# A change to a kernel

A Trainium2 kernel in Tile for eight cores. Each change is traced through the code before it is run; then its result is given, and at the end why.

## The inputs

From the reference program:

~~~python
D_MODEL = 1024
BATCH = 1
SEQ = 512
DEPTH = 1
N_POOL_GROUPS = 4
POOL_GROUP_DIM = 128
POOL_WIDTH = N_POOL_GROUPS * POOL_GROUP_DIM
POOL_WINDOWS = (2, 4, 8, 16)
ATT_HEADS = 4
ATT_QK_DIM = 64
ATT_V_DIM = 2 * ATT_QK_DIM
ATT_QK_WIDTH = ATT_HEADS * 2 * ATT_QK_DIM
ATT_WIDTH = ATT_HEADS * ATT_V_DIM
Q_BLOCK = 128
REC_HEADS = 4
REC_K_DIM = 128
REC_V_DIM = 128
REC_K_WIDTH = REC_HEADS * REC_K_DIM
REC_WIDTH = REC_HEADS * REC_V_DIM
REC_CHUNK = 64
N_BRANCHES = 3
FFN_HIDDEN = ((math.ceil(8 * D_MODEL / 3) + 255) // 256) * 256
NORM_EPS = 1e-6
IN_SIZES = (
    POOL_WIDTH,
    ATT_QK_WIDTH, ATT_QK_WIDTH, ATT_WIDTH,
    REC_K_WIDTH, REC_K_WIDTH, REC_K_WIDTH,
    REC_WIDTH, REC_WIDTH,
    N_BRANCHES * D_MODEL,
)
IN_COLS = (POOL_WIDTH + 2 * ATT_QK_WIDTH + ATT_WIDTH + 3 * REC_K_WIDTH
           + 2 * REC_WIDTH + N_BRANCHES * D_MODEL)
kernel_name = "hybrid_pool_diffattn_hgrn2_encoder"
_drawn_inputs = setup_float32
def setup_float32(seed: int = 0) -> dict:
    key = jax.random.key(0)
    ks = jax.random.split(key, 21)
    f32 = jnp.float32
    nrm = lambda k, shape: jax.random.normal(k, shape, f32)
    return {
        "x": nrm(ks[0], (BATCH, SEQ, D_MODEL)),
        "norm1_g": 1.0 + 0.02 * nrm(ks[1], (DEPTH, D_MODEL)),
        "w_in": nrm(ks[2], (DEPTH, D_MODEL, IN_COLS)) * D_MODEL ** -0.5,
        "pool_w": nrm(ks[3], (DEPTH, N_POOL_GROUPS, POOL_GROUP_DIM, POOL_GROUP_DIM)) * POOL_GROUP_DIM ** -0.5,
        "pool_scale": 1.0 + 0.1 * nrm(ks[4], (DEPTH, POOL_WIDTH)),
        "lam_q1": 0.1 * nrm(ks[5], (DEPTH, ATT_QK_DIM)),
        "lam_k1": 0.1 * nrm(ks[6], (DEPTH, ATT_QK_DIM)),
        "lam_q2": 0.1 * nrm(ks[7], (DEPTH, ATT_QK_DIM)),
        "lam_k2": 0.1 * nrm(ks[8], (DEPTH, ATT_QK_DIM)),
        "diff_norm_g": 1.0 + 0.02 * nrm(ks[9], (DEPTH, ATT_V_DIM)),
        "hgrn_lb": 0.5 * nrm(ks[10], (2, DEPTH, REC_K_WIDTH)),
        "hgrn_norm_g": 1.0 + 0.02 * nrm(ks[11], (DEPTH, REC_V_DIM)),
        "w_up_pool": nrm(ks[12], (DEPTH, POOL_WIDTH, D_MODEL)) * POOL_WIDTH ** -0.5,
        "w_up_attn": nrm(ks[13], (DEPTH, ATT_WIDTH, D_MODEL)) * ATT_WIDTH ** -0.5,
        "w_up_rec": nrm(ks[14], (DEPTH, REC_WIDTH, D_MODEL)) * REC_WIDTH ** -0.5,
        "w_out": nrm(ks[15], (DEPTH, D_MODEL, D_MODEL)) * D_MODEL ** -0.5,
        "norm2_g": 1.0 + 0.02 * nrm(ks[16], (DEPTH, D_MODEL)),
        "w_ffn_in": nrm(ks[17], (DEPTH, D_MODEL, 2 * FFN_HIDDEN)) * D_MODEL ** -0.5,
        "w_ffn_out": nrm(ks[18], (DEPTH, FFN_HIDDEN, D_MODEL)) * FFN_HIDDEN ** -0.5,
        "final_norm_g": 1.0 + 0.02 * nrm(ks[19], (D_MODEL,)),
    }
def setup_float32(seed=0):
    import zlib
    import numpy as np
    out = dict(_drawn_inputs(seed))
    spreads = {}
    factors = {'lam_q1': 64.0,
     'lam_k2': 3.634,
     'diff_norm_g': 6.507,
     'hgrn_norm_g': 22.987,
     'norm2_g': 4.542,
     'final_norm_g': 8.061,
     'pool_scale': 3.42}
    for name, (base, spread) in spreads.items():
        noise = np.random.default_rng([zlib.crc32(name.encode()), seed]).standard_normal(out[name].shape)
        drawn = base * np.exp(spread * noise) if base else spread * noise
        out[name] = __import__('jax').numpy.asarray(drawn.astype(out[name].dtype))
    for name, factor in factors.items():
        out[name] = (out[name] * factor).astype(out[name].dtype)
    return out
def setup_inputs():
    return {k: jnp.asarray(v).astype(jnp.bfloat16) for k, v in setup_float32(0).items()}
~~~

## The kernel

This version passes the check below. Parts that the changes do not touch are left out, as marked.

~~~python
import ml_dtypes
import numpy as np
from concourse import mybir
import concourse.bass as bass
A = mybir.AluOpType
AF = mybir.ActivationFunctionType
AX = mybir.AxisListType
BF = mybir.dt.bfloat16
F32 = mybir.dt.float32
U16 = mybir.dt.uint16
ds = bass.ds
NOSYNC = mybir.DependencyInfo(mybir.DependencyClass.NoSync, mybir.DependencyReason.DATA)
EPS = 1e-6
LEVELS = (1, 2, 4, 8, 16)
def input_shard_spec():
    return {}
def _bf(a):
    return np.ascontiguousarray(np.asarray(a, dtype=np.float32).astype(ml_dtypes.bfloat16))
def _tables():
    eye = np.eye(128, dtype=np.float32)
    q = np.arange(128)[:, None]
    toep = np.abs(q - (np.arange(896)[None, :] - 384)) - 256.0
# ... lines 23 to 48 left out
    mod16 = (np.arange(128)[:, None] // 4 == np.arange(128)[None, :] // 4).astype(np.float32)
    shared = np.concatenate([eye, np.ones((128, 128)), mdiag, z], axis=1)
    return _bf(percore), _bf(shared), masks.reshape(128, -1), mod16
def kernel(tc, ins, outs):
    nc = tc.nc
    V, S, G, T, Y = nc.vector, nc.scalar, nc.gpsimd, nc.tensor, nc.sync
    out = outs[0][0]
    GROUPS = [list(range(8))]
# ... lines 57 to 61 left out
    NSH = shared_np.shape[1]
    x = ins["x"][0]
    w_in = ins["w_in"][0].rearrange("(k p) c -> p k c", p=128)
    w_ffi = ins["w_ffn_in"][0].rearrange("(k p) c -> p k c", p=128)
    pid = Y.partition_id()
    sd = Y.snap(pid % 2)
    hd = Y.snap(pid // 2)
    with tc.sbuf_pool(name="sb", bufs=1) as sb, tc.psum_pool(name="ps", bufs=1) as pp:
        def ST(name, shape, d=BF, **k):
            return sb.tile(shape, d, name=name, **k)
        def PT(tag, bufs, shape=(128, 512), d=F32):
            return pp.tile(list(shape), d, name=tag, tag=tag, bufs=bufs)
        act_prev, act_cur, act_set = [], [], []
        def act(*a, **k):
            i = S.activation(*a, **k)
            for p in act_set:
                tc.add_manual_dep(i.ins, p.ins.name, NOSYNC, reason="table phase")
            act_cur.append(i)
            return i
        def table(name):
            p = S.preload_act_table_set(name)
            for i in act_cur or act_set:
                tc.add_manual_dep(p.ins, i.ins.name, NOSYNC, reason="table phase")
            act_cur.clear()
            act_set[:] = [p]
        tp = lambda shape=(128, 512), d=F32: PT("tp", 2, shape, d)
        mm = lambda shape=(128, 512), d=F32: PT("mm", 3, shape, d)
        rc = lambda shape=(128, 512), d=F32: PT("rc", 2, shape, d)
        shr = ST("shr", [128, NSH])
        vec = ST("vec", [19, 128])
# ... lines 92 to 95 left out
        S.dma_start(out=shr[:, 0:256], in_=shared_d[:, 0:256])
        S.dma_start(out=vec[0:8, :], in_=ins["norm1_g"][0].rearrange("(k p) -> k p", p=128))
        Y.dma_start(out=pcr[:, 0:128], in_=percore_d[ds(pid, 1), :, 0:128].rearrange("a p c -> (a p) c"))
        ident, ones, mdiag = shr[:, 0:128], shr[:, 128:256], shr[:, 256:384]
# ... lines 100 to 107 left out
        w_gt = ST("w_gt", [128, 8, 384])
        Y.dma_start(out=w_f[:], in_=w_in[:, :, ds(2560 + sd * 512 + hd * 128, 128)])
        Y.dma_start(out=w_q[:], in_=w_in[:, :, ds(2048 + hd * 128, 128)])
        Y.dma_start(out=shr[:, 256:NSH], in_=shared_d[:, 256:NSH])
        masks = ST("masks", [128, len(LEVELS), 128], U16)
        Y.dma_start(out=masks[:].rearrange("p l c -> p (l c)"), in_=masks_d[:, :])
        Y.dma_start(out=w_qk[:, :, 0:64], in_=w_in[:, :, ds(512 + pid * 64, 64)])
        Y.dma_start(out=w_qk[:, :, 64:128], in_=w_in[:, :, ds(1024 + pid * 64, 64)])
        Y.dma_start(out=pcr[:, 128:1664], in_=percore_d[ds(pid, 1), :, 128:1664].rearrange("a p c -> (a p) c"))
        Y.dma_start(out=w_viu[:, :, 0:128], in_=w_in[:, :, ds(1536 + hd * 128, 128)])
        Y.dma_start(out=vec[8:16, :], in_=ins["norm2_g"][0].rearrange("(k p) -> k p", p=128))
        Y.dma_start(out=w_viu[:, :, 128:256], in_=w_in[:, :, ds(3584 + hd * 128, 128)])
        Y.dma_start(out=vec[17:18, :], in_=ins["diff_norm_g"][0:1, :])
        Y.dma_start(out=vec[18:19, :], in_=ins["hgrn_norm_g"][0:1, :])
        Y.dma_start(out=w_viu[:, :, 256:320], in_=w_in[:, :, ds(pid * 64, 64)])
        lamv = ST("lamv", [128, 4, 64])
        def lam(n):
            k = ("lam_q1", "lam_k1", "lam_q2", "lam_k2")[n]
            Y.dma_start(out=lamv[:, n, :], in_=ins[k][0:1, :].broadcast_to([128, 64]))
        lam(0)
        Y.dma_start(out=w_g[:], in_=w_in[:, :, ds(4096 + hd * 128, 128)])
        lam(1)
        pw = ST("pw", [64, 128])
        x_own = ST("x_own", [64, 1024])
        mod16 = ST("mod16", [128, 128], F32)
        gfin = ST("gfin", [128, 256])
        w_up = ST("w_up", [128, 3, 4, 1024])
        small = {
            0: lambda: (Y.dma_start(out=pw[:], in_=ins["pool_w"][0].rearrange("g c d -> (g c) d")[ds(pid * 64, 64), :]),
                        Y.dma_start(out=vec[16:17, :], in_=ins["pool_scale"][0:1, ds(hd * 128, 128)])),
            1: lambda: (lam(2), lam(3)),
            2: lambda: Y.dma_start(out=x_own[0:32, :], in_=x[ds(pid * 32, 32), :]),
        }
        for n in (1, 0, 2):
            Y.dma_start(out=w_gt[:, :, 128 * n:128 * n + 128], in_=w_in[:, :, ds(4608 + n * 1024 + pid * 128, 128)])
            small[n]()
        small = {
            1: lambda: Y.dma_start(out=x_own[32:64, :], in_=x[ds(480 - pid * 32, 32), :]),
            0: lambda: Y.dma_start(out=mod16[:], in_=mod16_d[:, :]),
# ... lines 147 to 151 left out
        w_out = ST("w_out", [128, 8, 1024])
        w_fi = ST("w_fi", [128, 8, 704])
        w_fo = ST("w_fo", [128, 3, 1024])
        wo_r = ins["w_out"][0].rearrange("(k p) c -> p k c", p=128)
        wfo_d = ins["w_ffn_out"][0]
        def load_out(qs, rcv):
            for q in qs:
                G.tensor_copy(w_out[0:1, 2 * q, 0:1], rcv[0:1, 0, 0:1])
            for q in qs:
                Y.dma_start(out=w_out[:, 2 * q:2 * q + 2], in_=wo_r[:, 2 * q:2 * q + 2, :])
        def load_fi(n, rcv):
            G.tensor_copy(w_fi[0:1, 4 * n, 0::352], rcv[0:1, 0, 0:2])
            Y.dma_start(out=w_fi[:, 4 * n:4 * n + 4, 0:352], in_=w_ffi[:, 4 * n:4 * n + 4, ds(pid * 352, 352)])
            Y.dma_start(out=w_fi[:, 4 * n:4 * n + 4, 352:704], in_=w_ffi[:, 4 * n:4 * n + 4, ds(2816 + pid * 352, 352)])
        def load_fo(rcv):
            G.tensor_copy(w_fo[0:1, 0::2, 0:1], rcv[0:1, 0:2, 0:1])
            Y.dma_start(out=w_fo[:, 0:2, :], in_=wfo_d[ds(pid * 352, 256), :].rearrange("(k p) c -> p k c", p=128))
            Y.dma_start(out=w_fo[0:96, 2, :], in_=wfo_d[ds(pid * 352 + 256, 96), :])
# ... lines 170 to 172 left out
        G.memset(epsc[:], EPS)
        att = ST("att", [128, 4, 128])
        V.memset(att[:], 0.0)
        snd_g = [ST(f"snd_g{i}", [128, 8, 64]) for i in range(3)]
        rcv_g = [ST(f"rcv_g{i}", [128, 8, 64]) for i in range(3)]
        snd_a = ST("snd_a", [128, 8, 64])
        rcv_a = ST("rcv_a", [128, 8, 64])
        snd_b = ST("snd_b", [128, 8, 96])
        rcv_b = ST("rcv_b", [128, 8, 96])
        snd_c = ST("snd_c", [128, 8, 64])
        rcv_c = ST("rcv_c", [128, 8, 64])
        h2s = [ST(f"h2s{i}", [128, 256]) for i in range(2)]
        h2r = [ST(f"h2r{i}", [128, 8, 256]) for i in range(2)]
        fr = [ST(f"fr{i}", [128, 1024]) for i in range(4)]
        os_ = [ST(f"os{i}", [128, 256]) for i in range(2)]
        or_ = [ST(f"or{i}", [128, 8, 256]) for i in range(2)]
        shared_outs = [t[:] for t in (*rcv_g, rcv_a, rcv_b, rcv_c, *h2r, *fr, *or_)]
        with tc.collective(replica_groups=GROUPS, shared_outs=shared_outs, sems=17) as cc:
            sems = list(cc.sems)
            def send(dst, src, **k):
                dst, src = (t if isinstance(t, bass.AP) else t[:] for t in (dst, src))
                sem = sems.pop(0)
                inc = cc.remote_dma_broadcast_einops(dst, src, remote_sem=sem, **k)
                cc.wait_inc(sem, inc, acquire=[dst])
# ... lines 197 to 199 left out
            def warm(n, after=None, ps=None):
                for _ in range(n):
                    i = T.matmul((ps or pwm)[:], wz[:, 0:128], wz[:], start=True, stop=True)
                    if after is not None:
                        tc.add_manual_dep(i.ins, after.ins.name, NOSYNC, reason="PE order")
                return i
# ... lines 206 to 214 left out
            def sq_a(i):
                act(junk[:, 0:512], xt[i][:, 0:512], AF.Square, scale=1.0 / 32, accum_out=sa[i][:])
            def sq_v(i):
                V.tensor_tensor_reduce(junkf[:, 0:512], xt[i][:, 512:1024], xt[i][:, 512:1024], 1.0 / 1024, EPS,
                                       A.mult, A.add, ss[i][:])
            def add(i):
                V.tensor_tensor(ss[i][:], ss[i][:], sa[i][:], op=A.add)
                G.tensor_tensor(rs[i][:], ss[i][:], mhalf[:], op=A.pow)
            def scale(i, e):
                if e is V:
                    V.tensor_scalar(xt[i][:], xt[i][:], rs[i][:], None, op0=A.mult)
                else:
                    S.mul(xt[i][:], xt[i][:], rs[i][:])
            KG = ((0, 1, 2, 3), (4,), (5, 6, 7))
            def trans(i):
                pr_, ii = i // 2, i % 2
                for n, ks in enumerate(KG):
                    if ii == 0:
                        mk = mm if n == 2 else (tp, rc)[pr_]
                        pts[pr_, n] = mk((128, len(ks), 256), BF)
                    for k in ks:
                        T.transpose(pts[pr_, n][:, k - ks[0], 128 * ii:128 * ii + 128],
                                    xt[i][:, k * 128:k * 128 + 128], perm)
            def evac(pr_, kg, e):
                o = hT[:, kg, 256 * pr_:256 * pr_ + 256]
                n = 0 if kg < 4 else 1 if kg == 4 else 2
                p = pts[pr_, n][:, kg - KG[n][0]]
                if e is V:
                    V.tensor_scalar(o, p, g1[:, kg:kg + 1], None, op0=A.mult)
                else:
                    S.mul(o, p, g1[:, kg:kg + 1])
            ET = mybir.EngineType
# ... lines 247 to 284 left out
            def follow(a, b):
                tc.add_manual_dep(a.ins, b.ins.name, NOSYNC, reason="PE order")
            def proj(ps, w, cols, pos=slice(0, 512), after=None):
                for k in (0, 5, 1, 6, 2, 7, 3, 4):
                    i = T.matmul(ps, w[:, k, cols], hT[:, k, pos], start=(k == 0), stop=(k == 4))
                    if after is not None:
                        follow(i, after)
                return i
            def slots(dst, lo, width):
                d = dst[:, :, lo:lo + width]
                return (d[:, :, 0:32], slice(0, 256)), (d[:, ::-1, 32:64], slice(256, 512))
# ... lines 296 to 298 left out
            K = ST("K", [128, 512])
            Q = ST("Q", [128, 512])
# ... lines 301 to 309 left out
            def compact(kt, qt):
                ps = rc((128, 128))
                for b in range(16):
                    j, q = b // 4, b % 4
                    T.matmul(ps[32 * q:32 * q + 32, 32 * j:32 * j + 32], kt[:, 32 * b:32 * b + 32],
                             qt[:, 32 * b:32 * b + 32], start=True, stop=True, tile_position=(0, 32 * q))
                return ps
            def viu_mm(i, ks):
                if i not in vps:
                    vps[i] = PT("pz", 1, (128, 320))
                for k in ks:
                    T.matmul(vps[i][:], hT[:, k, 128 * i:128 * i + 128], w_viu[:, k, :], start=(k == 0), stop=(k == 7))
                if 7 in ks:
                    S.copy(viu[:, i, :], vps[i][:])
            def score(i):
                sps[i] = mm()
                T.matmul(sps[i][:], qT[:, 128 * i:128 * i + 128], kT[:], start=True, stop=True)
            def softmax(i):
                ps = sps[i]
                nmx = ST(f"nmx{i}", [128, 1], F32)
                V.tensor_tensor_reduce(ps[:], ps[:], toep[:, 384 - 128 * i:896 - 128 * i], -1.0, 3.0e38,
                                       A.add, A.min, nmx[:])
                pes[i] = ST(f"pe{i}", [128, 512])
                rts[i] = ST(f"l{i}", [128, 1], F32)
                act(pes[i][:], ps[:], AF.Exp, bias=nmx[:], scale=-1.0, accum_out=rts[i][:])
            def normal(i):
                r = ST(f"r{i}", [128, 1], F32)
                V.reciprocal(r[:], rts[i][:])
                V.tensor_scalar(pes[i][:], pes[i][:], r[:], None, op0=A.mult)
            def ptrans(i, e):
                pt = tp((128, 4, 128), BF)
                for k in range(4):
                    T.transpose(pt[:, k], pes[i][:, 128 * k:128 * k + 128], ident)
                e(pT[:, :, 128 * i:128 * i + 128], pt[:])
            def level(m):
                n = 512 // m
                if m <= 16:
                    ps = compact(K, Q)
                elif m == 32:
                    ps = rc((128, 128))
                    for i in range(8):
                        q, j = 2 * (i % 2), i // 2
                        T.matmul(ps[32 * q:32 * q + 32, 32 * j:32 * j + 32], K[:, 64 * i:64 * i + 32],
                                 Q[:, 64 * i + 32:64 * i + 64], start=True, stop=True, tile_position=(0, 32 * q))
                elif m == 64:
                    ps = rc((64, 4, 64))
                    for j in range(4):
                        T.matmul(ps[:, j], K[:, 128 * j:128 * j + 64], Q[:, 128 * j + 64:128 * j + 128],
                                 start=True, stop=True)
                elif m == 128:
                    ps = rc((128, 2, 128))
                    for j in range(2):
                        T.matmul(ps[:, j], K[:, 256 * j:256 * j + 128], Q[:, 256 * j + 128:256 * j + 256],
                                 start=True, stop=True)
                else:
                    ps = rc((128, 2, 256))
                    for j in range(2):
                        T.matmul(ps[:, j], K[:, 128 * j:128 * j + 128], Q[:, 256:512], start=True, stop=True)
                if m < 256:
                    qv = Q[:].rearrange("p (n h m) -> p n h m", h=2, m=m)[:, :, 1]
                    kv = K[:].rearrange("p (n h m) -> p n h m", h=2, m=m)[:, :, 0]
                    tv = tots[m][:].rearrange("p (n h) -> p n h", h=2)
                    G.tensor_tensor(kv, kv, tv[:, :, 1].unsqueeze(2).broadcast_to([128, n // 2, m]), op=A.mult)
                    V.tensor_tensor(qv, qv, tv[:, :, 0].unsqueeze(2).broadcast_to([128, n // 2, m]), op=A.mult)
                if m <= 16:
                    V.copy_predicated(comp[:], masks[:, LEVELS.index(m), :], ps[:])
                elif m == 32:
                    for q in range(4):
                        S.copy(att[32 * q:32 * q + 32, :, 32 * q:32 * q + 32],
                               comp[32 * q:32 * q + 32, :].rearrange("p (j t) -> p j t", t=32))
                    for q in (0, 2):
                        S.copy(att[32 * q:32 * q + 32, :, 32 * q + 32:32 * q + 64],
                               ps[32 * q:32 * q + 32, :].rearrange("p (j t) -> p j t", t=32))
                elif m == 64:
                    S.copy(att[0:64, :, 64:128], ps[:])
                elif m == 128:
                    S.copy(a2[:], ps[:])
                else:
                    S.copy(a4[:], ps[:])
            def total(m):
                tv = tots[m][:].rearrange("p (n h) -> p n h", h=2)
                tots[2 * m] = ST(f"tot{m}", [128, 256 // m], F32)
                V.tensor_tensor(tots[2 * m][:], tv[:, :, 0], tv[:, :, 1], op=A.mult)
            with tc.manual_schedule(engines={ET.PE, ET.Activation, ET.DVE}):
# ... lines 394 to 419 left out
                viu_mm(0, range(5, 8))
                score(0)
                level(4)
                softmax(0)
                score(1)
                viu_mm(1, range(0, 4))
                level(8)
                softmax(1)
                score(2)
                viu_mm(1, range(4, 8))
                level(16)
                softmax(2)
                score(3)
                viu_mm(2, range(0, 4))
                normal(0)
                level(32)
                softmax(3)
                viu_mm(2, range(4, 8))
                ptrans(0, V.tensor_copy)
                level(64)
                normal(1)
                normal(2)
                viu_mm(3, range(0, 4))
                ptrans(1, V.tensor_copy)
                level(128)
                normal(3)
                viu_mm(3, range(4, 8))
                ptrans(2, S.copy)
                level(256)
                ptrans(3, V.tensor_copy)
                lp = ST("lp", [128, 2, 64], F32)
# ... lines 451 to 453 left out
            def gate_mm(n, ps, ks=(0, 5, 1, 6, 2, 7, 3, 4)):
                for k in ks:
                    T.matmul(ps[:], w_gt[:, k, 128 * n:128 * n + 128], hT[:, k, :], start=(k == 0), stop=(k == 4))
            def gate_out(n, ps):
                for d, p in slots(snd_g[n], 0, 64):
                    act(d, ps[:, p].rearrange("e (s i) -> e s i", i=32), AF.Tanh, scale=0.5)
                send(rcv_g[n], snd_g[n], rearrange=a2a)
                if n == 1:
                    load_out((3,), rcv_g[n])
                elif n == 0:
                    load_fi(0, rcv_g[n])
                else:
                    load_fi(1, rcv_g[n])
                    load_fo(rcv_g[n])
            def stat_sq(n, o):
                sq = ST(f"sq{n}", [128, 256])
                act(sq[:], o[:].rearrange("p h t -> p (h t)"), AF.Square)
                return sq
            def stat_mm(n, sq):
                ps = tp((128, 2))
                for c in range(2):
                    T.matmul(ps[:, c:c + 1], sq[:, 128 * c:128 * c + 128], ones[:, 0:1], start=True, stop=True)
                ms = ST(f"ms{n}", [128, 2], F32)
                V.tensor_scalar(ms[:], ps[:], 1.0 / 128, EPS, op0=A.mult, op1=A.add)
                rv = ST(f"rv{n}", [128, 2], F32)
                G.tensor_tensor(rv[:], ms[:], mhalf[:].broadcast_to([128, 2]), op=A.pow)
                return rv
            def stat_bc(n, rv):
                dg = ST(f"dg{n}", [128, 2, 128])
                pb = tp((128, 2, 128))
                for c in range(2):
                    V.tensor_scalar(dg[:, c], ident, rv[:, c:c + 1], None, op0=A.mult)
                    T.matmul(pb[:, c], ones, dg[:, c], start=True, stop=True)
                return pb[:].rearrange("p c q -> p (c q)").rearrange("p (h t) -> p h t", t=64)
            mts = {}
            def up_mm(n, y, e):
                ps = mm((128, 4, 64))
                for q in range(4):
                    jd = 2 * q + e
                    for h in range(4):
                        T.matmul(ps[:, q], w_up[:, n, h, 128 * jd:128 * jd + 128], y[:, h, :],
                                 start=(h == 0), stop=(h == 3))
                return ps
            def gate_mul(n, ps, e):
                mts[n, e] = ST(f"mt{n}{e}", [128, 4, 64])
                src = rcv_g[n][:, 0::2, :] if e == 0 else rcv_g[n][:, 1::2, ::-1]
                V.scalar_tensor_tensor(mts[n, e][:], src, 1.0, ps[:], op0=A.add, op1=A.mult)
            with tc.manual_schedule(engines={ET.PE, ET.Activation, ET.DVE}):
                po = mm()
                for k in range(4):
# ... lines 504 to 517 left out
                for d, p in slots(snd_c, 0, 64):
                    V.tensor_copy(d, pr[:, p].rearrange("e (s i) -> e s i", i=32))
                send(rcv_c, snd_c, rearrange=a2a)
                load_out((0, 1), rcv_a)
                act(ls[:], ls[:], AF.Exp)
                nlam = ST("nlam", [128, 1], F32)
                V.tensor_tensor(nlam[:], ls[:, 1:2], ls[:, 0:1], op=A.subtract)
# ... lines 525 to 558 left out
                V.scalar_tensor_tensor(snd_b[:, :, 64:96], tg[:].rearrange("e (s i) -> e s i", i=32), 1.0,
                                       pg[:].rearrange("e (s i) -> e s i", i=32), op0=A.add, op1=A.mult)
                send(rcv_b, snd_b, rearrange=a2a)
                load_out((2,), rcv_b)
                pg1 = PT("pz", 1)
                gate_mm(1, pg1)
                orr = ST("orr", [128, 4, 64], F32)
                V.tensor_tensor(orr[:], rcv_c[:, 0::2, :], rcv_c[:, 1::2, ::-1], op=A.add)
                sqa = stat_sq(0, oa)
                sqr = stat_sq(1, orr)
                rva = stat_mm(0, sqa)
                pg0 = rc()
                gate_mm(0, pg0, (0, 5, 1))
                rvr = stat_mm(1, sqr)
                gate_out(1, pg1)
                gate_mm(0, pg0, (6, 2, 7))
                hna = stat_bc(0, rva)
                gate_mm(0, pg0, (3, 4))
                hnr = stat_bc(1, rvr)
                ya = ST("ya", [128, 4, 64])
                V.scalar_tensor_tensor(ya[:], oa[:], gatt[:], hna, op0=A.mult, op1=A.mult)
                gate_out(0, pg0)
                px = [mm((128, 4, 64)), tp((128, 4, 64))]
                for jo in range(8):
                    T.matmul(px[jo // 4][:, jo % 4], x_own[:, 128 * jo:128 * jo + 128], ident[0:64, 0:64],
                             start=(jo % 4 == 0), stop=False, skip_group_check=True)
# ... lines 585 to 591 left out
                V.tensor_tensor(yp[:], rcv_b[:, 0::2, 0:64], rcv_b[:, 1::2, 63::-1], op=A.add)
                pg2 = rc()
                gate_mm(2, pg2, (0, 5, 1, 6))
                pua = [up_mm(1, ya, e) for e in range(2)]
                gate_mm(2, pg2, (2, 7, 3, 4))
                gate_out(2, pg2)
                table("natural_log_exp_and_others")
                for e in range(2):
                    gate_mul(1, pua[e], e)
                mg = ST("mg", [128, 2, 4, 64])
                for e in range(2):
                    pup = up_mm(0, yp, e)
                    gate_mul(0, pup, e)
                    V.tensor_tensor(mts[0, e][:], mts[0, e][:], mts[1, e][:], op=A.add)
                for e in range(2):
                    pur = up_mm(2, yr, e)
                    gate_mul(2, pur, e)
                    V.tensor_tensor(mg[:, e], mts[0, e][:], mts[2, e][:], op=A.add)
                for hf in range(2):
                    for e in range(2):
                        for j in range(4):
                            for jo in range(4 * hf, 4 * hf + 4):
                                lw = T.matmul(px[hf][:, jo % 4], w_out[:, 2 * j + e, 128 * jo:128 * jo + 128],
                                              mg[:, e, j, :], start=False, stop=(e == 1 and j == 3 and jo % 4 == 3),
                                              skip_group_check=True)
            sq2 = ST("sq2", [128, 8, 64])
            x1g = ST("x1g", [128, 8, 64], F32)
# ... lines 619 to 630 left out
            ln2 = ST("ln2", [128, 64], F32)
            act(ln2[:], p2[:], AF.Ln, scale=1.0 / 1024, bias=epsc[:])
            rs2 = ST("rs2", [128, 64], F32)
            act(rs2[:], ln2[:], AF.Exp, scale=-0.5)
            for hf in range(2):
                t = slice(32 * hf, 32 * hf + 32)
                V.tensor_tensor(h2s[hf][:].rearrange("p (k i) -> p k i", i=32), x1g[:, :, t],
                                rs2[:, t].unsqueeze(1).broadcast_to([128, 8, 32]), op=A.mult)
                send(h2r[hf], h2s[hf], repeat="R p f -> S p R f")
            for hf in range(2):
                S.copy(x1b[:, 4 * hf:4 * hf + 4], px[hf][:])
            table("silu_and_others")
            px1 = tp((64, 8, 128), BF)
            for jo in range(8):
# ... lines 645 to 648 left out
            x1d = nc.dram_tensor("x1d", [64, 1024], BF, kind="Internal")
# ... lines 650 to 655 left out
            fs = [ST(f"fs{i}", [128, 1024], tag=f"xt{i}") for i in range(4)]
            rows = (128, 128, 96)
            hids = [ST(f"hid{hf}", [128, 3, 2, 8, 16]) for hf in range(2)]
            def ffn_in(hf, n):
                h2v = h2r[hf][:].rearrange("p r (k i) -> p r k i", i=32)
                hid, rw = hids[hf], rows[n]
                ps = mm((128, 2, 256))
                for u in range(2):
                    for k in range(8):
                        c0 = 352 * u + 128 * n
                        T.matmul(ps[0:rw, u].rearrange("p (r i) -> p r i", i=32), w_fi[:, k, c0:c0 + rw],
                                 h2v[:, :, k, :], start=(k == 0), stop=(k == 7))
                sg = ST(f"sg{hf}{n}", [128, 256])
                act(sg[0:rw], ps[0:rw, 0], AF.Silu)
                V.tensor_tensor(hid[0:rw, n].rearrange("p j r a -> p r j a"),
                                sg[0:rw].rearrange("p (r j a) -> p r j a", r=8, j=2),
                                ps[0:rw, 1].rearrange("p (r j a) -> p r j a", r=8, j=2), op=A.mult)
            def ffn_out(p):
                hid, jj = hids[p // 2], p % 2
                nc_ = 4 if p == 3 else 2
                wc = 1024 // nc_
                for c in range(nc_):
                    ps = rc((128, wc)) if c % 2 == 0 else (mm if p > 1 else tp)((128, wc))
                    for n, rw in enumerate(rows):
                        T.matmul(ps[:], hid[0:rw, n, jj].rearrange("p r a -> p (r a)"),
                                 w_fo[0:rw, n, wc * c:wc * c + wc], start=(n == 0), stop=(n == 2))
                    (V.tensor_copy if c % 2 else S.copy)(fs[p][:, wc * c:wc * c + wc], ps[:])
                    if p == 3 and c % 2 == 1:
                        h = slice(512 * (c // 2), 512 * (c // 2) + 512)
                        send(fr[p][:, h], fs[p][:, h], rearrange="R (S a) f -> S (R a) f")
                if p < 3:
                    send(fr[p], fs[p], rearrange="R (S a) f -> S (R a) f")
            def fin_sum(p):
                hf, jj = p // 2, p % 2
                o = 64 * jj
                pz = pzt[jj]()
                T.matmul(pz[:], ident[o:o + 64, :], x1z[o:o + 64, hf, :], start=True, stop=False)
                for b in range(4):
                    T.matmul(pz[:], zsel[:, 67 - o - b:195 - o - b], fr[p][:, 256 * b:256 * b + 256],
                             start=False, stop=(b == 3))
                sj = ST(f"sj{p}", [128, 256])
                sz = ST(f"sz{p}", [128, 1], F32)
                r = slice(o, o + 64)
                act(sj[r], pz[r], AF.Square, accum_out=sz[r])
                return pz, sz
            def fin_norm(p, pz, sz):
                hf, jj = p // 2, p % 2
                r = slice(64 * jj, 64 * jj + 64)
                pm = rc((128, 1))
                T.matmul(pm[:], mod16[r, :], sz[r], start=True, stop=True)
                mz = ST(f"mz{p}", [128, 1], F32)
                rz = ST(f"rz{p}", [128, 1], F32)
                if hf == 0:
                    V.tensor_scalar(mz[:], pm[:], 1.0 / 1024, EPS, op0=A.mult, op1=A.add)
                    G.tensor_tensor(rz[:], mz[:], mhalf[:], op=A.pow)
                else:
                    act(mz[:], pm[:], AF.Ln, scale=1.0 / 1024, bias=epsc[:])
                    act(rz[:], mz[:], AF.Exp, scale=-0.5)
                V.scalar_tensor_tensor(os_[hf][r], pz[r], rz[r], gfin[r], op0=A.mult, op1=A.mult)
                send(or_[hf][r], os_[hf][r], repeat="R p f -> S p R f")
            with tc.manual_schedule(engines={ET.PE}):
                for n in range(3):
                    ffn_in(0, n)
                ffn_in(1, 0)
                ffn_out(0)
                ffn_out(1)
                ffn_in(1, 1)
                z0 = fin_sum(0)
                ffn_in(1, 2)
                fin_norm(0, *z0)
                z1 = fin_sum(1)
                ffn_out(2)
                fin_norm(1, *z1)
                table("natural_log_exp_and_others")
                ffn_out(3)
                pw3 = mm()
                warm(4, None, pw3)
                z2 = fin_sum(2)
                fin_norm(2, *z2)
                warm(2, None, pw3)
                z3 = fin_sum(3)
                fin_norm(3, *z3)
            for p in range(4):
                jj = p % 2
                o5 = out.rearrange("(hf r jj a) (b i) -> hf jj a b r i", hf=2, r=8, jj=2, b=4)[p // 2, jj]
                src = or_[p // 2][64 * jj:64 * jj + 64]
                if p >= 2:
                    src = src[:, ::-1, :]
                Y.dma_start(out=o5.rearrange("a b r i -> (a b) r i"), in_=src)
~~~

## The check

Each version is built for the chip and then run in the instruction-level simulator with its race detector on. The run must end, and the outputs must be finite and agree with the reference within bounds. A version can fail by a data race, a semaphore race, a deadlock, NaN or inf, wrong values, a read of memory that it has not written, or a refusal by the build. The simulator fills memory that was never written with NaN and refuses most reads of bytes that still belong to an earlier tile. Tile gives a tile its slot at its first write; tiles of one tag take their slots in the order in which the code first writes them, while other ready work may be reordered; a deadlock over slots is found when the kernel is built. The race detector takes semaphore waits and drains, with what follows from them, as order. Queue order serves between TensorE's matmuls and transposes, except in the row-tile case below; on another engine it does not order a compute instruction's write after an earlier compute instruction's read, whatever the distance. It also counts as data races, when nothing orders them, two engines on one PSUM bank and 32-partition quadrant, reads included; two matmuls from different row tiles of one tiling mode into one bank and quadrant; and two Pool instructions in which different Q7 cores both read or both write the same 16 partitions, the cores being counted from each operand's start partition. A wait on an engine's compute instruction covers its earlier compute instructions. Most reads of SBUF or PSUM bytes last written under another tensor's name are refused, padding included.

## Change 1, to the kernel above

~~~diff
--- before.py
+++ after.py
@@ -132,15 +132,14 @@
         mod16 = ST("mod16", [128, 128], F32)
         gfin = ST("gfin", [128, 256])
         w_up = ST("w_up", [128, 3, 4, 1024])
-        small = {
-            0: lambda: (Y.dma_start(out=pw[:], in_=ins["pool_w"][0].rearrange("g c d -> (g c) d")[ds(pid * 64, 64), :]),
-                        Y.dma_start(out=vec[16:17, :], in_=ins["pool_scale"][0:1, ds(hd * 128, 128)])),
-            1: lambda: (lam(2), lam(3)),
-            2: lambda: Y.dma_start(out=x_own[0:32, :], in_=x[ds(pid * 32, 32), :]),
-        }
-        for n in (1, 0, 2):
-            Y.dma_start(out=w_gt[:, :, 128 * n:128 * n + 128], in_=w_in[:, :, ds(4608 + n * 1024 + pid * 128, 128)])
-            small[n]()
+        Y.dma_start(out=pw[:], in_=ins["pool_w"][0].rearrange("g c d -> (g c) d")[ds(pid * 64, 64), :])
+        Y.dma_start(out=w_gt[:, :, 0:256], in_=w_in[:, :, ds(4608 + pid * 256, 256)])
+        Y.dma_start(out=vec[16:17, :], in_=ins["pool_scale"][0:1, ds(hd * 128, 128)])
+        lam(2)
+        jdr = Y.snap((pid // 4) * 512 + sd * 256 + (hd % 2) * 128)
+        Y.dma_start(out=w_gt[:, :, 256:384], in_=w_in[:, :, ds(6656 + jdr, 128)])
+        lam(3)
+        Y.dma_start(out=x_own[0:32, :], in_=x[ds(pid * 32, 32), :])
         small = {
             1: lambda: Y.dma_start(out=x_own[32:64, :], in_=x[ds(480 - pid * 32, 32), :]),
             0: lambda: Y.dma_start(out=mod16[:], in_=mod16_d[:, :]),
@@ -154,15 +153,16 @@
         w_fo = ST("w_fo", [128, 3, 1024])
         wo_r = ins["w_out"][0].rearrange("(k p) c -> p k c", p=128)
         wfo_d = ins["w_ffn_out"][0]
-        def load_out(qs, rcv):
+        def load_out(qs, rcv=None):
             for q in qs:
-                G.tensor_copy(w_out[0:1, 2 * q, 0:1], rcv[0:1, 0, 0:1])
-            for q in qs:
+                if rcv is not None:
+                    G.tensor_copy(w_out[0:1, 2 * q, 0:1], rcv[0:1, 0, 0:1])
                 Y.dma_start(out=w_out[:, 2 * q:2 * q + 2], in_=wo_r[:, 2 * q:2 * q + 2, :])
-        def load_fi(n, rcv):
-            G.tensor_copy(w_fi[0:1, 4 * n, 0::352], rcv[0:1, 0, 0:2])
-            Y.dma_start(out=w_fi[:, 4 * n:4 * n + 4, 0:352], in_=w_ffi[:, 4 * n:4 * n + 4, ds(pid * 352, 352)])
-            Y.dma_start(out=w_fi[:, 4 * n:4 * n + 4, 352:704], in_=w_ffi[:, 4 * n:4 * n + 4, ds(2816 + pid * 352, 352)])
+        load_out((0, 1))
+        def load_fi(n, rcv, u):
+            G.tensor_copy(w_fi[0:1, 4 * n, 352 * u:352 * u + 1], rcv[0:1, 0, 0:1])
+            Y.dma_start(out=w_fi[:, 4 * n:4 * n + 4, 352 * u:352 * u + 352],
+                        in_=w_ffi[:, 4 * n:4 * n + 4, ds(2816 * u + pid * 352, 352)])
         def load_fo(rcv):
             G.tensor_copy(w_fo[0:1, 0::2, 0:1], rcv[0:1, 0:2, 0:1])
             Y.dma_start(out=w_fo[:, 0:2, :], in_=wfo_d[ds(pid * 352, 256), :].rearrange("(k p) c -> p k c", p=128))
@@ -173,8 +173,8 @@
         G.memset(epsc[:], EPS)
         att = ST("att", [128, 4, 128])
         V.memset(att[:], 0.0)
-        snd_g = [ST(f"snd_g{i}", [128, 8, 64]) for i in range(3)]
-        rcv_g = [ST(f"rcv_g{i}", [128, 8, 64]) for i in range(3)]
+        snd_g = [ST(f"snd_g{i}", [128, 8, 128 - 64 * i]) for i in range(2)]
+        rcv_g = [ST(f"rcv_g{i}", [128, 8, 128 - 64 * i]) for i in range(2)]
         snd_a = ST("snd_a", [128, 8, 64])
         rcv_a = ST("rcv_a", [128, 8, 64])
         snd_b = ST("snd_b", [128, 8, 96])
@@ -374,9 +374,6 @@
                 if m <= 16:
                     V.copy_predicated(comp[:], masks[:, LEVELS.index(m), :], ps[:])
                 elif m == 32:
-                    for q in range(4):
-                        S.copy(att[32 * q:32 * q + 32, :, 32 * q:32 * q + 32],
-                               comp[32 * q:32 * q + 32, :].rearrange("p (j t) -> p j t", t=32))
                     for q in (0, 2):
                         S.copy(att[32 * q:32 * q + 32, :, 32 * q + 32:32 * q + 64],
                                ps[32 * q:32 * q + 32, :].rearrange("p (j t) -> p j t", t=32))
@@ -386,6 +383,10 @@
                     S.copy(a2[:], ps[:])
                 else:
                     S.copy(a4[:], ps[:])
+            def copies(m):
+                for q in range(4):
+                    S.copy(att[32 * q:32 * q + 32, :, 32 * q:32 * q + 32],
+                           comp[32 * q:32 * q + 32, :].rearrange("p (j t) -> p j t", t=32))
             def total(m):
                 tv = tots[m][:].rearrange("p (n h) -> p n h", h=2)
                 tots[2 * m] = ST(f"tot{m}", [128, 256 // m], F32)
@@ -420,31 +421,32 @@
                 viu_mm(0, range(5, 8))
                 score(0)
                 level(4)
+                viu_mm(1, range(0, 4))
                 softmax(0)
                 score(1)
-                viu_mm(1, range(0, 4))
                 level(8)
+                viu_mm(1, range(4, 8))
                 softmax(1)
                 score(2)
-                viu_mm(1, range(4, 8))
                 level(16)
+                viu_mm(2, range(0, 4))
                 softmax(2)
                 score(3)
-                viu_mm(2, range(0, 4))
                 normal(0)
                 level(32)
+                ptrans(0, V.tensor_copy)
+                viu_mm(2, range(4, 8))
                 softmax(3)
-                viu_mm(2, range(4, 8))
-                ptrans(0, V.tensor_copy)
                 level(64)
+                copies(32)
                 normal(1)
                 normal(2)
+                ptrans(1, V.tensor_copy)
                 viu_mm(3, range(0, 4))
-                ptrans(1, V.tensor_copy)
                 level(128)
                 normal(3)
+                ptrans(2, S.copy)
                 viu_mm(3, range(4, 8))
-                ptrans(2, S.copy)
                 level(256)
                 ptrans(3, V.tensor_copy)
                 lp = ST("lp", [128, 2, 64], F32)
@@ -455,16 +457,15 @@
                 for k in ks:
                     T.matmul(ps[:], w_gt[:, k, 128 * n:128 * n + 128], hT[:, k, :], start=(k == 0), stop=(k == 4))
             def gate_out(n, ps):
-                for d, p in slots(snd_g[n], 0, 64):
+                for d, p in slots(snd_g[n // 2], 64 * (n % 2), 64):
                     act(d, ps[:, p].rearrange("e (s i) -> e s i", i=32), AF.Tanh, scale=0.5)
-                send(rcv_g[n], snd_g[n], rearrange=a2a)
+                if n > 0:
+                    send(rcv_g[n - 1], snd_g[n - 1], rearrange=a2a)
                 if n == 1:
-                    load_out((3,), rcv_g[n])
-                elif n == 0:
-                    load_fi(0, rcv_g[n])
-                else:
-                    load_fi(1, rcv_g[n])
-                    load_fo(rcv_g[n])
+                    load_fi(0, rcv_g[0], 1)
+                if n == 2:
+                    load_fi(1, rcv_g[1], 0)
+                    load_fi(1, rcv_g[1], 1)
             def stat_sq(n, o):
                 sq = ST(f"sq{n}", [128, 256])
                 act(sq[:], o[:].rearrange("p h t -> p (h t)"), AF.Square)
@@ -486,18 +487,24 @@
                     T.matmul(pb[:, c], ones, dg[:, c], start=True, stop=True)
                 return pb[:].rearrange("p c q -> p (c q)").rearrange("p (h t) -> p h t", t=64)
             mts = {}
-            def up_mm(n, y, e):
-                ps = mm((128, 4, 64))
-                for q in range(4):
-                    jd = 2 * q + e
+            JD = ((0, 1, 4, 5), (2, 3, 6, 7))
+            def up_mm(n, y, e, alloc):
+                ps = alloc((128, 4, 64))
+                for q, jd in enumerate(JD[e]):
                     for h in range(4):
                         T.matmul(ps[:, q], w_up[:, n, h, 128 * jd:128 * jd + 128], y[:, h, :],
                                  start=(h == 0), stop=(h == 3))
                 return ps
             def gate_mul(n, ps, e):
                 mts[n, e] = ST(f"mt{n}{e}", [128, 4, 64])
-                src = rcv_g[n][:, 0::2, :] if e == 0 else rcv_g[n][:, 1::2, ::-1]
-                V.scalar_tensor_tensor(mts[n, e][:], src, 1.0, ps[:], op0=A.add, op1=A.mult)
+                if n == 2:
+                    src = rcv_g[1][:, e::2].rearrange("p (a t) i -> p a t i", t=2)
+                else:
+                    src = rcv_g[0][:].rearrange("p r (t i) -> p r t i", i=64)[:, 4 * n + e:4 * n + 4:2]
+                if e == 1:
+                    src = src[:, :, :, ::-1]
+                V.scalar_tensor_tensor(mts[n, e][:].rearrange("p (a t) i -> p a t i", t=2), src, 1.0,
+                                       ps[:].rearrange("p (a t) i -> p a t i", t=2), op0=A.add, op1=A.mult)
             with tc.manual_schedule(engines={ET.PE, ET.Activation, ET.DVE}):
                 po = mm()
                 for k in range(4):
@@ -518,7 +525,8 @@
                 for d, p in slots(snd_c, 0, 64):
                     V.tensor_copy(d, pr[:, p].rearrange("e (s i) -> e s i", i=32))
                 send(rcv_c, snd_c, rearrange=a2a)
-                load_out((0, 1), rcv_a)
+                load_out((2,), rcv_a)
+                load_out((3,), rcv_c)
                 act(ls[:], ls[:], AF.Exp)
                 nlam = ST("nlam", [128, 1], F32)
                 V.tensor_tensor(nlam[:], ls[:, 1:2], ls[:, 0:1], op=A.subtract)
@@ -559,26 +567,26 @@
                 V.scalar_tensor_tensor(snd_b[:, :, 64:96], tg[:].rearrange("e (s i) -> e s i", i=32), 1.0,
                                        pg[:].rearrange("e (s i) -> e s i", i=32), op0=A.add, op1=A.mult)
                 send(rcv_b, snd_b, rearrange=a2a)
-                load_out((2,), rcv_b)
-                pg1 = PT("pz", 1)
-                gate_mm(1, pg1)
+                load_fi(0, rcv_b, 0)
+                pg0 = PT("pz", 1)
+                gate_mm(0, pg0)
                 orr = ST("orr", [128, 4, 64], F32)
                 V.tensor_tensor(orr[:], rcv_c[:, 0::2, :], rcv_c[:, 1::2, ::-1], op=A.add)
                 sqa = stat_sq(0, oa)
                 sqr = stat_sq(1, orr)
                 rva = stat_mm(0, sqa)
-                pg0 = rc()
-                gate_mm(0, pg0, (0, 5, 1))
+                pg1 = rc()
+                gate_mm(1, pg1, (0, 5, 1))
                 rvr = stat_mm(1, sqr)
-                gate_out(1, pg1)
-                gate_mm(0, pg0, (6, 2, 7))
+                gate_out(0, pg0)
+                gate_mm(1, pg1, (6, 2, 7))
                 hna = stat_bc(0, rva)
-                gate_mm(0, pg0, (3, 4))
+                gate_mm(1, pg1, (3, 4))
                 hnr = stat_bc(1, rvr)
                 ya = ST("ya", [128, 4, 64])
                 V.scalar_tensor_tensor(ya[:], oa[:], gatt[:], hna, op0=A.mult, op1=A.mult)
-                gate_out(0, pg0)
-                px = [mm((128, 4, 64)), tp((128, 4, 64))]
+                gate_out(1, pg1)
+                px = [PT("pz", 1, (128, 4, 64)), tp((128, 4, 64))]
                 for jo in range(8):
                     T.matmul(px[jo // 4][:, jo % 4], x_own[:, 128 * jo:128 * jo + 128], ident[0:64, 0:64],
                              start=(jo % 4 == 0), stop=False, skip_group_check=True)
@@ -592,7 +600,7 @@
                 V.tensor_tensor(yp[:], rcv_b[:, 0::2, 0:64], rcv_b[:, 1::2, 63::-1], op=A.add)
                 pg2 = rc()
                 gate_mm(2, pg2, (0, 5, 1, 6))
-                pua = [up_mm(1, ya, e) for e in range(2)]
+                pua = [up_mm(1, ya, e, mm) for e in range(2)]
                 gate_mm(2, pg2, (2, 7, 3, 4))
                 gate_out(2, pg2)
                 table("natural_log_exp_and_others")
@@ -600,18 +608,18 @@
                     gate_mul(1, pua[e], e)
                 mg = ST("mg", [128, 2, 4, 64])
                 for e in range(2):
-                    pup = up_mm(0, yp, e)
+                    pup = up_mm(0, yp, e, (mm, rc)[e])
                     gate_mul(0, pup, e)
                     V.tensor_tensor(mts[0, e][:], mts[0, e][:], mts[1, e][:], op=A.add)
                 for e in range(2):
-                    pur = up_mm(2, yr, e)
+                    pur = up_mm(2, yr, e, (rc, mm)[e])
                     gate_mul(2, pur, e)
                     V.tensor_tensor(mg[:, e], mts[0, e][:], mts[2, e][:], op=A.add)
                 for hf in range(2):
                     for e in range(2):
                         for j in range(4):
                             for jo in range(4 * hf, 4 * hf + 4):
-                                lw = T.matmul(px[hf][:, jo % 4], w_out[:, 2 * j + e, 128 * jo:128 * jo + 128],
+                                lw = T.matmul(px[hf][:, jo % 4], w_out[:, JD[e][j], 128 * jo:128 * jo + 128],
                                               mg[:, e, j, :], start=False, stop=(e == 1 and j == 3 and jo % 4 == 3),
                                               skip_group_check=True)
             sq2 = ST("sq2", [128, 8, 64])
@@ -631,14 +639,15 @@
             ln2 = ST("ln2", [128, 64], F32)
             act(ln2[:], p2[:], AF.Ln, scale=1.0 / 1024, bias=epsc[:])
             rs2 = ST("rs2", [128, 64], F32)
-            act(rs2[:], ln2[:], AF.Exp, scale=-0.5)
+            rs2_i = act(rs2[:], ln2[:], AF.Exp, scale=-0.5)
             for hf in range(2):
                 t = slice(32 * hf, 32 * hf + 32)
                 V.tensor_tensor(h2s[hf][:].rearrange("p (k i) -> p k i", i=32), x1g[:, :, t],
                                 rs2[:, t].unsqueeze(1).broadcast_to([128, 8, 32]), op=A.mult)
                 send(h2r[hf], h2s[hf], repeat="R p f -> S p R f")
+            load_fo(h2r[0][:, 0:2].rearrange("p r (k i) -> p r k i", i=32)[:, :, 0])
             for hf in range(2):
-                S.copy(x1b[:, 4 * hf:4 * hf + 4], px[hf][:])
+                follow(S.copy(x1b[:, 4 * hf:4 * hf + 4], px[hf][:]), rs2_i)
             table("silu_and_others")
             px1 = tp((64, 8, 128), BF)
             for jo in range(8):
@@ -656,15 +665,22 @@
             fs = [ST(f"fs{i}", [128, 1024], tag=f"xt{i}") for i in range(4)]
             rows = (128, 128, 96)
             hids = [ST(f"hid{hf}", [128, 3, 2, 8, 16]) for hf in range(2)]
-            def ffn_in(hf, n):
+            fps = {}
+            def ffn_in(hf, n, part=None):
                 h2v = h2r[hf][:].rearrange("p r (k i) -> p r k i", i=32)
                 hid, rw = hids[hf], rows[n]
-                ps = mm((128, 2, 256))
+                if part != 1:
+                    fps[hf, n] = mm((128, 2, 256))
+                ps = fps[hf, n]
                 for u in range(2):
+                    if part is not None and part != u:
+                        continue
                     for k in range(8):
                         c0 = 352 * u + 128 * n
                         T.matmul(ps[0:rw, u].rearrange("p (r i) -> p r i", i=32), w_fi[:, k, c0:c0 + rw],
                                  h2v[:, :, k, :], start=(k == 0), stop=(k == 7))
+                if part == 0:
+                    return
                 sg = ST(f"sg{hf}{n}", [128, 256])
                 act(sg[0:rw], ps[0:rw, 0], AF.Silu)
                 V.tensor_tensor(hid[0:rw, n].rearrange("p j r a -> p r j a"),
@@ -674,14 +690,25 @@
                 hid, jj = hids[p // 2], p % 2
                 nc_ = 4 if p == 3 else 2
                 wc = 1024 // nc_
-                for c in range(nc_):
-                    ps = rc((128, wc)) if c % 2 == 0 else (mm if p > 1 else tp)((128, wc))
-                    for n, rw in enumerate(rows):
-                        T.matmul(ps[:], hid[0:rw, n, jj].rearrange("p r a -> p (r a)"),
+                pss = {}
+                def part(c, ns):
+                    if c not in pss:
+                        pss[c] = (rc if c % 2 == 0 else mm if p > 1 else tp)((128, wc))
+                    for n in ns:
+                        rw = rows[n]
+                        T.matmul(pss[c][:], hid[0:rw, n, jj].rearrange("p r a -> p (r a)"),
                                  w_fo[0:rw, n, wc * c:wc * c + wc], start=(n == 0), stop=(n == 2))
-                    (V.tensor_copy if c % 2 else S.copy)(fs[p][:, wc * c:wc * c + wc], ps[:])
-                    if p == 3 and c % 2 == 1:
-                        h = slice(512 * (c // 2), 512 * (c // 2) + 512)
+                def done(c):
+                    (V.tensor_copy if c % 2 else S.copy)(fs[p][:, wc * c:wc * c + wc], pss[c][:])
+                for c0 in range(0, nc_, 2):
+                    part(c0, (0, 1))
+                    part(c0 + 1, (0, 1))
+                    part(c0, (2,))
+                    done(c0)
+                    part(c0 + 1, (2,))
+                    done(c0 + 1)
+                    if p == 3:
+                        h = slice(256 * c0, 256 * c0 + 512)
                         send(fr[p][:, h], fs[p][:, h], rearrange="R (S a) f -> S (R a) f")
                 if p < 3:
                     send(fr[p], fs[p], rearrange="R (S a) f -> S (R a) f")
@@ -689,20 +716,19 @@
                 hf, jj = p // 2, p % 2
                 o = 64 * jj
                 pz = pzt[jj]()
-                T.matmul(pz[:], ident[o:o + 64, :], x1z[o:o + 64, hf, :], start=True, stop=False)
+                T.matmul(pz[:], ident, x1z[:, hf, :], start=True, stop=False)
                 for b in range(4):
                     T.matmul(pz[:], zsel[:, 67 - o - b:195 - o - b], fr[p][:, 256 * b:256 * b + 256],
                              start=False, stop=(b == 3))
                 sj = ST(f"sj{p}", [128, 256])
                 sz = ST(f"sz{p}", [128, 1], F32)
-                r = slice(o, o + 64)
-                act(sj[r], pz[r], AF.Square, accum_out=sz[r])
+                act(sj[:], pz[:], AF.Square, accum_out=sz[:])
                 return pz, sz
             def fin_norm(p, pz, sz):
                 hf, jj = p // 2, p % 2
                 r = slice(64 * jj, 64 * jj + 64)
                 pm = rc((128, 1))
-                T.matmul(pm[:], mod16[r, :], sz[r], start=True, stop=True)
+                T.matmul(pm[:], mod16[:], sz[:], start=True, stop=True)
                 mz = ST(f"mz{p}", [128, 1], F32)
                 rz = ST(f"rz{p}", [128, 1], F32)
                 if hf == 0:
@@ -711,8 +737,9 @@
                 else:
                     act(mz[:], pm[:], AF.Ln, scale=1.0 / 1024, bias=epsc[:])
                     act(rz[:], mz[:], AF.Exp, scale=-0.5)
-                V.scalar_tensor_tensor(os_[hf][r], pz[r], rz[r], gfin[r], op0=A.mult, op1=A.mult)
+                os_i.append(V.scalar_tensor_tensor(os_[hf][r], pz[r], rz[r], gfin[r], op0=A.mult, op1=A.mult))
                 send(or_[hf][r], os_[hf][r], repeat="R p f -> S p R f")
+            os_i = []
             with tc.manual_schedule(engines={ET.PE}):
                 for n in range(3):
                     ffn_in(0, n)
@@ -721,19 +748,20 @@
                 ffn_out(1)
                 ffn_in(1, 1)
                 z0 = fin_sum(0)
-                ffn_in(1, 2)
+                ffn_in(1, 2, 0)
+                z1 = fin_sum(1)
                 fin_norm(0, *z0)
-                z1 = fin_sum(1)
+                ffn_in(1, 2, 1)
+                fin_norm(1, *z1)
                 ffn_out(2)
-                fin_norm(1, *z1)
                 table("natural_log_exp_and_others")
                 ffn_out(3)
                 pw3 = mm()
-                warm(4, None, pw3)
+                warm(3, None, pw3)
                 z2 = fin_sum(2)
-                fin_norm(2, *z2)
                 warm(2, None, pw3)
                 z3 = fin_sum(3)
+                fin_norm(2, *z2)
                 fin_norm(3, *z3)
             for p in range(4):
                 jj = p % 2
@@ -741,4 +769,7 @@
                 src = or_[p // 2][64 * jj:64 * jj + 64]
                 if p >= 2:
                     src = src[:, ::-1, :]
-                Y.dma_start(out=o5.rearrange("a b r i -> (a b) r i"), in_=src)
+                od = Y.dma_start(out=o5.rearrange("a b r i -> (a b) r i"), in_=src)
+                if p == 2:
+                    tc.add_manual_dep(od.ins, os_i[3].ins.name, mybir.DependencyInfo(
+                        mybir.DependencyClass.Sync, mybir.DependencyReason.DATA), reason="last gather first")
~~~

### Trace

1. The hunks in order.
   - Loads: `w_gt[:, :, 0:256]` takes columns 4608 + pid*256, `w_gt[:, :, 256:384]` takes 6656 + `jdr`; small loads move.
   - `load_out((0, 1))` is ungated; `load_fi` gains `u`.
   - `snd_g`/`rcv_g` become two tiles, widths 128 and 64.
   - Diagonal `att` copies move to `copies(32)`; `viu_mm`, `ptrans`, `softmax` are reordered.
   - `gate_out` sends for n = 1 and 2 only; `gate_mul` reads the two `rcv_g` tiles by rank stride; `up_mm` and the `w_out` index use `JD`.
   - `px[0]` moves from tag mm to pz; `up_mm` takes mm or rc.
   - `load_fo` waits on `h2r[0]`; the `x1b` copies follow `rs2_i`.
   - `ffn_in` and `ffn_out` are split; `fin_sum` and `fin_norm` use 128 rows and move.
   - An output DMA waits on `os_i[3]`.

2. Do the gate columns reach the right multiply? Core r holds global blocks 2r and 2r+1 of sixteen, so cores 0-3 hold branch 0 and cores 4-7 branch 1, with jd = 2(r%4)+t. For n=0, e=0, `4 * n + e:4 * n + 4:2` gives r = 0, 2, so jd 0, 1, 4, 5, which is `JD[0]`. For n=1, e=1, r = 5, 7 gives 2, 3, 6, 7, which is `JD[1]`. Branch 2: with r = 4a+2b+c, `jdr`/128 = 4a+2c+b. Ranks 0, 2, 4, 6 give 0, 1, 4, 5; ranks 1, 3, 5, 7 give 2, 3, 6, 7. The last column is 6656+896+128 = 7680, equal to `IN_COLS`; the first load ends at 4608+1792+256 = 6656.

3. Is the reversal still tied to the right thing? Formerly `rcv_g[n][:, 1::2, ::-1]` reversed data from odd ranks. Now e=1 picks odd ranks in all three branches and `src[:, :, :, ::-1]` reverses i. Ranks and token order agree.

4. Are the operands of `gate_mul` legal? Source, PSUM and output are all [128, 2, 2, 64]. One tensor input is PSUM, within the Trainium skill's limit of one for VectorE. The source has three free steps (256, 64, ±1); the FFN `tensor_tensor` already uses three on the same engine. The skill names three-pattern 3-D layouts for the two-tensor form, with nothing here exceeding three free steps.

5. Are `snd_g` bytes written before sending? n=0 writes columns 0:64 of `snd_g[0]`, n=1 writes 64:128, and the send follows both. n=2 fills `snd_g[1]` and sends. `slots` covers all eight ranks in both 32-wide halves. Sends total a, b, c (3) + gates 2 + h2 2 + fr 5 + or 4 = 16; before, 17. With `sems=17` the pop never runs dry and one semaphore stays unused, so no two sends share one.

6. Are all weights still loaded? `w_out`: q = 0, 1 early, 2 after `rcv_a`, 3 after `rcv_c`, so eight chunks. `w_fi`: (0,0), (0,1), (1,0), (1,1). `w_fo`: the gate is `h2r[0][:, 0:2]` viewed [128, 2, 8, 32], indexed to [128, 2, 32]; `rcv[0:1, 0:2, 0:1]` is [1, 2, 1], matching `w_fo[0:1, 0::2, 0:1]`. Each Pool copy writes an element that the DMA rewrites, a dependency Tile tracks. All start at partition 0, so the same Q7 core serves them.

7. Can those receive waits close a cycle across cores? Each waits on an exchange whose send is written earlier; the send of a, c, b, g or h2[0] needs no weight gated on that same exchange. `w_fo` is first read in `ffn_out`, after h2. No cycle.

8. The attention reorder. Tag pz has one slot: `vps[1]` is written after the `S.copy` of `vps[0]`, which precedes it in the Activation order. `vps[2]` starts after `viu_mm(1, range(4, 8))`, whose copy comes before `softmax(1)`; its inputs include nothing from `vps[2]`. `ptrans(0)` comes before `viu_mm(2, range(4, 8))`; it needs `normal(0)`, which needs Exp 0, earlier on every stream. `ptrans(1)` needs `normal(1)`, also earlier. `vps[3]` waits for the `viu[2]` copy, already ahead. `score(3)` takes slot 0 of mm after Exp 0. This closes with slots (pz 1, mm 3, tp 2).

9. Is `comp` intact at `copies(32)`? Its last writer is the `copy_predicated` of `level(16)`; `level(64)` writes `att[0:64, :, 64:128]`. The block q=2 at columns 64:96 lies on partitions 64-95 and q=3 likewise below, so no overlap. `att` is read in the next section.

10. Slots in the gate section. `px[0]` takes pz after `gate_out(0, pg0)` has read it. `pua` takes two mm slots, `pup` one mm then rc, `pur` rc then mm. The second rc waits for an earlier rc reader, the next for the tanh of `pg2`, already earlier; the last mm waits for `gate_mul(1)`. No forward wait. Whether the left-out p2 lines claim pz while `px[0]` is live cannot be read.

11. Does `follow(S.copy(...), rs2_i)` loop? `rs2` needs `ln2` and `p2`; `x1b` is not printed as an input of either. `follow` is a same-engine order edge, forward in code. `load_fo` stands after the h2 sends.

12. FFN halves. `fps[1, 2]` keeps its mm slot from part 0 to part 1; between come `fin_sum(1)` and an rc. The u=1 `start` clears the bank's bits, but u=0 has finished, and the skill says data are not cleared. `ffn_out` interleaves two accumulations in two tags, hence two banks, so neither start clears the other. For p=3, c0=2 gives slice 512:1024.

13. Does the full-row `fin_sum` alter rows in use? Identity over 128 rows gives row q its own `x1z` row, both halves already read by the earlier version for each hf. The selector's start 67-o-b places column 67+4a at row o+4a+b. The z table is left out, so its zeros elsewhere cannot be read; but foreign rows reach nothing: `mod16` groups by p//4, so halves never mix, and foreign `sz` is multiplied by zero while finite. Both `os_` and `gfin` still use r.

14. Now z1 opens before `fin_norm(0)`, and z3 before `fin_norm(2)`. Could both want one slot? `pzt[jj]()` picks an entry by jj, 0 then 1. Its definition is left out; with distinct tags both stay live and rc serves `pm`. z2 reuses entry 0 after `fin_norm(0)` in code order.

15. `os_i` is filled in order p = 0 to 3, so `os_i[3]` exists at the output loop. The DMA for p=2 waits on a local VectorE result that needs no output DMA. No cycle.

16. Weighing: the riskiest new access is the `rcv_g[0]` read by rank stride, closed by `JD = ((0, 1, 4, 5), (2, 3, 6, 7))` matching `jdr` and pid*256. Next come slot deadlocks on pz and `pzt`, which no printed line produces. The forecast is that the version passes.

Verdict before the run: it passes the check (chance of passing: 80 in 100).

### Result

The version was refused by the build.

~~~text
AssertionError: scalar_tensor_tensor: in0 lowers to [[1024, 128], [256, 2], [64, 2], [-1, 64]], which has 3 free dimensions of more than one element; the compiler back end takes at most two besides the partition dimension (contiguous dimensions merge: slice or rearrange the operand so that they do, or issue one scalar_tensor_tensor per outer index) (the compiler back end: "ScalarTensorTensor instruction requires 2D or 3D inputs")
~~~

## Why change 1 failed

Another version passed the same check. Against the failing version:

~~~diff
--- before.py
+++ after.py
@@ -492,19 +492,18 @@
                 ps = alloc((128, 4, 64))
                 for q, jd in enumerate(JD[e]):
                     for h in range(4):
-                        T.matmul(ps[:, q], w_up[:, n, h, 128 * jd:128 * jd + 128], y[:, h, :],
+                        T.matmul(ps[:, q], w_up[:, n, h, 128 * jd:128 * jd + 128],
+                                 y[:, h, ::-1] if e else y[:, h, :],
                                  start=(h == 0), stop=(h == 3))
                 return ps
             def gate_mul(n, ps, e):
                 mts[n, e] = ST(f"mt{n}{e}", [128, 4, 64])
                 if n == 2:
-                    src = rcv_g[1][:, e::2].rearrange("p (a t) i -> p a t i", t=2)
-                else:
-                    src = rcv_g[0][:].rearrange("p r (t i) -> p r t i", i=64)[:, 4 * n + e:4 * n + 4:2]
-                if e == 1:
-                    src = src[:, :, :, ::-1]
-                V.scalar_tensor_tensor(mts[n, e][:].rearrange("p (a t) i -> p a t i", t=2), src, 1.0,
-                                       ps[:].rearrange("p (a t) i -> p a t i", t=2), op0=A.add, op1=A.mult)
+                    V.scalar_tensor_tensor(mts[n, e][:], rcv_g[1][:, e::2], 1.0, ps[:], op0=A.add, op1=A.mult)
+                    return
+                src = rcv_g[0][:, 4 * n + e:4 * n + 4:2]
+                V.scalar_tensor_tensor(mts[n, e][:].rearrange("p (a t) i -> p a (t i)", t=2), src, 1.0,
+                                       ps[:].rearrange("p (a t) i -> p a (t i)", t=2), op0=A.add, op1=A.mult)
             with tc.manual_schedule(engines={ET.PE, ET.Activation, ET.DVE}):
                 po = mm()
                 for k in range(4):
@@ -620,7 +619,7 @@
                         for j in range(4):
                             for jo in range(4 * hf, 4 * hf + 4):
                                 lw = T.matmul(px[hf][:, jo % 4], w_out[:, JD[e][j], 128 * jo:128 * jo + 128],
-                                              mg[:, e, j, :], start=False, stop=(e == 1 and j == 3 and jo % 4 == 3),
+                                              mg[:, e, j, ::-1] if e else mg[:, e, j, :], start=False, stop=(e == 1 and j == 3 and jo % 4 == 3),
                                               skip_group_check=True)
             sq2 = ST("sq2", [128, 8, 64])
             x1g = ST("x1g", [128, 8, 64], F32)
~~~

The rule comes from the message: `scalar_tensor_tensor` takes at most two free dimensions of more than one element per operand, after contiguous ones merge.

For branches 0 and 1 in `gate_mul`, the slice `rcv_g[0][:].rearrange("p r (t i) -> p r t i", i=64)[:, 4 * n + e:4 * n + 4:2]` has free shape [2, 2, 64]. A partition row is 8*128 = 1024 elements. Taking every second rank gives step 256, t has step 64, i has step 1. With e=0, t and i merge, since 64 elements of step 1 meet step 64: [256, 2], [1, 128], two dimensions. With e=1, `src = src[:, :, :, ::-1]` makes the last step -1, so t and i no longer merge and three remain: the printed [256, 2], [64, 2], [-1, 64].

The repair drops that reversal. It moves it to matmul moving operands: `y[:, h, ::-1] if e else y[:, h, :]` brings the products into the received order, and `mg[:, e, j, ::-1] if e else mg[:, e, j, :]` restores token order. The gate operand is then `rcv_g[0][:, 4 * n + e:4 * n + 4:2]`, steps 256 and 1, viewed with `p a (t i)` on the other operands. The values stay the same, and no operand of the call keeps three free dimensions, which cures the fault.

On a chip. The build refuses this version, so no program exists and nothing reaches a chip.

The trace in hindsight. Step 4 went wrong. It counted the "three free steps (256, 64, ±1)" itself and then passed them because "the FFN `tensor_tensor` already uses three on the same engine". That is a different instruction; its limit was assumed to hold for `scalar_tensor_tensor`. The step's appeal to the skill's 3-D layouts concerns the two-tensor form, which says nothing of this one.

The printed code held a hint: the earlier kernel's `gate_mul` used `rcv_g[n][:, 1::2, ::-1]`, two free dimensions, and the other printed `scalar_tensor_tensor` calls stay at two or fewer. The limit itself is given by the message. The step also missed that only e=1 of branches 0 and 1 fails, since e=0 merges. Its steps (256, 64, ±1) do not describe branch 2 either: there `rcv_g[1][:, e::2]` gives 256, 128 and ±1, the first two merge, and two dimensions remain with or without the reversal. Step 16 then ranked the rank stride and the slots as the risks, left out the dimension limit, and its forecast of a pass was wrong.

Step 8 says `score(3)` takes "slot 0 of mm after Exp 0"; `trans` also takes tag mm, so the slot's number is not shown, but the slot is the one that `score(0)` held, and the order that the step draws from it stands.

To carry over. When a change regroups the operand of a `scalar_tensor_tensor`, write out each operand's steps and merge them separately for the reversed and unreversed cases; a -1 step inside a positive outer step stops the merge, and another instruction's allowance on the same engine is no evidence.
